# Conformer convolution and state-space mixer block with routed mixture of experts

A Trainium2 kernel in raw Bass, and a series of changes to it. Each change is traced through the code, then its result is given.

The kernel runs a convolution branch and a state-space branch over 320 tokens, projects them back, and then routes each token to two of 32 experts. Every engine has its own program in one block, and counted semaphores order the engines. In the expert phase the Pool gathers up to 64 token rows into `gat[b]`. The tensor engine transposes and multiplies them, the scalar and vector engines form `hid[b]` and `yo[b]`, and the Pool scatters `yo[b]` to DRAM, with two buffers alternating by `b`. If an expert has more than `CAP` tokens, an overflow branch makes four more passes over all experts with the single buffers of index 0 and the `sl_` semaphores.

## The inputs

The reference program's inputs, by name, type and shape:

~~~text
x_prompt: float32 [1, 256, 1024]
x_sample: float32 [8, 8, 1024]
state_conf_conv: float32 [1, 8, 30, 1024]
state_ssm_conv: float32 [1, 8, 3, 1536]
state_ssm: float32 [1, 8, 16, 64, 128]
ln_mix: float32 [1, 1024]
w_in: float32 [1, 1024, 4624]
conf_dw_w: float32 [1, 31, 1024]
conf_dw_b: float32 [1, 1024]
conf_ln_g: float32 [1, 1024]
conf_ln_b: float32 [1, 1024]
ssm_conv_w: float32 [1, 4, 1536]
ssm_conv_b: float32 [1, 1536]
ssm_dt_bias: float32 [1, 16]
ssm_a_log: float32 [1, 16]
ssm_d: float32 [1, 16]
ssm_norm_g: float32 [1, 1024]
w_out: float32 [1, 2048, 1024]
ln_ffn: float32 [1, 1024]
router_group_w: float32 [1, 1024, 4]
router_group_b: float32 [1, 4]
router_expert_w: float32 [1, 4, 1024, 8]
router_expert_b: float32 [1, 4, 8]
expert_w_gate: float32 [1, 32, 1024, 512]
expert_w_up: float32 [1, 32, 1024, 512]
expert_w_down: float32 [1, 32, 512, 1024]
ln_final: float32 [1024]
~~~

## The kernel

This version passes the check below. Parts that the changes do not touch are left out, as marked.

~~~python
from contextlib import ExitStack
import concourse.bass as bass
from concourse import mybir
ALU = mybir.AluOpType
ACT = mybir.ActivationFunctionType
AX = mybir.AxisListType
F32 = mybir.dt.float32
I32 = mybir.dt.int32
P = 128
D = 1024
KD = D // P
TP = 256
NB, TB = 8, 8
TS = NB * TB
T = TP + TS
TILES = [(0, 128), (128, 128), (256, 64)]
NC = D // P
KW = 31
HIST = KW - 1
SW = 4
SH = SW - 1
H, HD, NS, G = 16, 64, 128, 2
XBC = D + 2 * G * NS
XC_N = XBC // P
C_UA, C_UB, C_Z, C_X, C_DT = 0, D, 2 * D, 3 * D, 3 * D + XBC
SEQ_W = HIST + TB
U_W = HIST + TP + NB * SEQ_W
XSEQ_W = SH + TB
X_W = SH + TP + NB * XSEQ_W
EPS = 1e-6
NE, EG, NG = 32, 8, 4
FE = 512
CAP = 64
MAXPASS = T // CAP
BIG = 8192.0
R = 6
UNIT = 4096
UNITS = ["ub0", "ua0", "ub1", "ua1", "x0", "x1", "x2", "z0", "z1", "o0", "o1", "o2", "o3"]
N_MIX = len(UNITS)
R_DWB, R_LNG, R_LNB, R_NG, N_PAR = KW, KW + 1, KW + 2, KW + 3, KW + 4
# ... lines 41 to 83 left out
JOBS = bank_jobs()
J = {name: n for n, (name, _) in enumerate(JOBS)}
RANK = {}
# ... lines 87 to 89 left out
def build(nc, A, O):
    hn_dram = nc.dram_tensor("hn_scratch", (T, D), F32).ap()
    ye_dram = nc.dram_tensor("ye_scratch", (T * 4, D // 2), F32).ap()
    with ExitStack() as ctx:
        def sb(name, shape, dt=F32):
            return ctx.enter_context(nc.sbuf_tensor(name, shape, dt))
        sems = {}
        def S(name):
            if name not in sems:
                sems[name] = ctx.enter_context(nc.semaphore("s_" + name))
            return sems[name]
        bank = [ctx.enter_context(nc.psum_tensor(f"bank{i}", [P, 512], F32)) for i in range(8)]
# ... lines 102 to 169 left out
        hn = xcf[:, 0:3 * D].rearrange("p (r d) -> p r d", r=3)
        gat = [rb[0:CAP, D * b:D * b + D] for b in range(2)]
        xgt = [ra[:, 2560 + 512 * b:3072 + 512 * b].rearrange("p (k s) -> p k s", k=KD) for b in range(2)]
        hidt = [ra[:, 3584 + 256 * b:3840 + 256 * b].rearrange("p (k s) -> p k s", k=4) for b in range(2)]
        sil = [zf[0:CAP, 512 * b:512 * b + 512] for b in range(2)]
        hid = [zf[0:CAP, 1024 + 512 * b:1536 + 512 * b] for b in range(2)]
        yo = [yf[:, 512 * b:512 * b + 512] for b in range(2)]
        wr = zf[:, 2048:2048 + KD * 36].rearrange("p (k n) -> p k n", k=KD)
        rbias = zf[:, 2336:2372]
        gfin = vf[:, 0:D]
        at = [4096]
        def moe(n):
            at[0] += n
            assert at[0] <= NC * U_W + KD * T
            return ra[:, at[0] - n:at[0]]
        r3 = lambda t: t.rearrange("p (r n) -> p r n", r=3)
        lg = r3(moe(3 * 36))
        e1, e2, aa, pos = (r3(moe(3 * NE)) for _ in range(4))
        og, sg4, t4 = (r3(moe(3 * NG)) for _ in range(3))
        le, o1, o2, s8, t8 = (r3(moe(3 * EG)) for _ in range(5))
        t32 = r3(moe(3 * NE))
        cols = moe(3 * 16).rearrange("p (n r) -> p n r", r=3)
        val = [moe(3 * 3 * NE).rearrange("p (r c e) -> p r c e", r=3, c=3) for _ in range(2)]
        osel = moe(3 * 2 * P).rearrange("p (r w s) -> p r w s", r=3, w=2)
        slotno = moe(P)
        desc4, desc8, tokid, halfrow = moe(NG), moe(EG), moe(3), moe(1)
        cnt, wsl = moe(NE), moe(NE + 1)
        gidx = moe(NE + 1).bitcast(I32)
        sidx = moe(NE + 1).bitcast(I32)
        gcur = [moe(1).bitcast(I32) for _ in range(2)]
        scur = [moe(1).bitcast(I32) for _ in range(2)]
        mcount = moe(1).bitcast(I32)
        wait_word = moe(6)
        M_SSUM, M_G1, M_M1, M_M2, M_E, M_R, M_W1, M_W2, M_S1, M_S2, M_T = range(11)
        def toks(r):
            return slice(TILES[r][0], TILES[r][0] + TILES[r][1])
        def bc(ap, shape):
            return ap.to_broadcast(shape)
        def wait(eng, sem, value):
            if isinstance(value, int) and value <= 0:
                return
            eng.wait_ge(sem, value)
        def wait_apart(eng, sem, value):
            eng.wait_ge(S("ident"), 1)
            eng.wait_ge(sem, value)
        filled = S("filled")
        free = {"act": S("act_read"), "dve": S("dve_read")}
        def take(pe, *name):
            n = J[name]
            if n >= 8:
                pe.wait_ge(free[JOBS[n - 8][1]], RANK[n - 8] + 1)
            return bank[n % 8]
        def got(eng, *name):
            eng.wait_ge(filled, J[name] + 1)
            return bank[J[name] % 8]
        def read_of(name):
            n = J[name]
            return free[JOBS[n][1]], RANK[n] + 1
        def after_read(eng, *name):
            eng.wait_ge(*read_of(name))
        ring_in = [S(f"ring_in{s}") for s in range(R)]
        def landed(eng, unit):
            n = UNITS.index(unit)
            eng.wait_ge(ring_in[n % R], 16 * (n // R + 1))
            return ring[:, n % R, :]
        slot_pre = [len([n for n in range(N_MIX) if n % R == s]) for s in range(R)]
        u_slot = [(N_MIX + m) % R for m in range(R)]
        ctx.enter_context(nc.allow_non_contiguous_dma(reason="small parameters and state rows"))
        block = ctx.enter_context(nc.Block())
        w_in = A["w_in"][0].rearrange("(p k) c -> p k c", k=KD)
        w_out = A["w_out"][0].rearrange("(c p) n -> p c n", p=P)
        def expert_src(m, e):
            w = [A["expert_w_gate"], A["expert_w_up"], A["expert_w_down"]][m % 3]
            v = w[0, bass.ds(e, 1)].rearrange("e a b -> (e a) b")
            return v.rearrange("(p k) f -> p (k f)", p=P)
        @block.sync
        def _(sp_):
            for r, (t0, n) in enumerate(TILES):
                src = A["x_prompt"][0, t0:t0 + n, :] if r < 2 else A["x_sample"].rearrange("b t d -> (b t) d")
                sp_.dma_start(xt[0:n, r, :], src).then_inc(S("x_in"), 16)
            last = {"ub0": ("in", "a", 3), "ua0": ("in", "a", 3), "ub1": ("in", "a", 7), "ua1": ("in", "a", 7),
                    "x0": ("in", "x", 3), "x1": ("in", "x", 7), "x2": ("in", "x", 11),
                    "z0": ("in", "z", 3), "z1": ("in", "z", 7)}
            col = {"ub": C_UB, "ua": C_UA, "x": C_X, "z": C_Z}
            def slot_free(n):
                if n >= R:
                    old = UNITS[n - R]
                    if old == "o3":
                        sp_.wait_ge(filled, J[("outs",)] + 1)
                    elif old[0] == "o":
                        sp_.wait_ge(S("wo_used"), int(old[1]) + 1)
                    else:
                        sp_.wait_ge(filled, J[last[old]] + 1)
            for n, unit in enumerate(UNITS):
                slot_free(n)
                kind, i = unit[:-1], int(unit[-1])
                if kind == "o":
                    dst, src = ring[:, n % R, :].rearrange("p (c n) -> p c n", c=4), w_out[:, 4 * i:4 * i + 4, :]
                else:
                    c0 = col[kind] + 512 * i
                    dst, src = ring[:, n % R, :].rearrange("p (k c) -> p k c", k=KD), w_in[:, :, c0:c0 + 512]
                sp_.dma_start(dst, src).then_inc(ring_in[n % R], 16)
            for m in range(R):
                slot_free(N_MIX + m)
                sp_.dma_start(ring[:, u_slot[m], :], expert_src(m, m // 3)).then_inc(ring_in[u_slot[m]], 16)
            with sp_.Fori(1, NE // 2) as i:
                for m in range(R):
                    b = m // 3
                    sp_.wait_ge(S("gu_done") if m % 3 < 2 else S("dn_done"), 2 * i + b - 1)
                    sp_.dma_start(ring[:, u_slot[m], :], expert_src(m, 2 * i + b)).then_inc(ring_in[u_slot[m]], 16)
            sp_.wait_ge(S("count_ready"), 1)
            over = sp_.value_load(mcount[0:1, 0:1], min_val=0, max_val=T)
            with sp_.If(over > CAP):
                sp_.wait_ge(S("dn_done"), NE)
                with sp_.Fori(0, MAXPASS - 1) as q:
                    with sp_.Fori(0, NE) as e:
                        sp_.wait_ge(S("sl_next"), q * NE + e + 1)
                        for m in range(3):
                            sp_.dma_start(ring[:, m, :], expert_src(m, e)).then_inc(S("sl_w"), 16)
            sp_.wait_ge(S("ye_all"), 1)
            sp_.wait_ge(S("dn_done"), NE)
            ye_tok = ye_dram.rearrange("(t c) n -> t (c n)", c=4)
            for r, (t0, n) in enumerate(TILES):
                sp_.dma_start(ring[0:n, r, 0:2 * D], ye_tok[t0:t0 + n, :]).then_inc(S("ye_in"), 16)
            for r, (t0, n) in enumerate(TILES):
                sp_.wait_ge(S("y_final"), r + 1)
                dst = O["y_prompt"][0, t0:t0 + n, :] if r < 2 else O["y_sample"].rearrange("b t d -> (b t) d")
                sp_.dma_start(dst, xt[0:n, r, :]).then_inc(S("y_out"), 16)
            sp_.wait_ge(S("y_out"), 48)
        @block.gpsimd
        def _(pool):
            own = [0]
            def link(ins):
                own[0] += 1
                ins.then_inc(S("pool_own"), 1)
                pool.wait_ge(S("pool_own"), own[0])
            pool.memset(rst[:, :], 1.0)
            link(pool.memset(ssq[:, :], 0.0))
            pool.memset(ssq[:, 7:8], EPS).then_inc(S("eps"), 1)
            for m in (ident, before, later):
                pool.memset(m[:, :], 0.0)
            for m in (tri, ones, trib, laterb, bmask):
# ... lines 312 to 314 left out
            sel = lambda o, pat, op, fill, base, cm: pool.affine_select(
                out=o, in_=o, compare_op=op, fill=fill, base=base, pattern=pat, channel_multiplier=cm)
            sel(ident[:, :], [[-1, P]], ALU.not_equal, 1.0, 0, 1).then_inc(S("ident"), 1)
            sel(tri[:, :], [[1, P]], ALU.is_ge, 0.0, 0, -1)
            sel(later[:, :], [[1, P]], ALU.is_ge, 1.0, 0, -1)
# ... lines 320 to 346 left out
            for k in range(1, KW):
                link(pool.tensor_tensor(tmp4, u_seq[:, :, :, k:k + TB], w4(par, k, NC), ALU.mult))
                ins = pool.tensor_tensor(acc, acc, tmp4, ALU.add)
                if k < KW - 1:
                    link(ins)
                else:
                    ins.then_inc(S("conv_s"), 1)
            pool.wait_ge(S("conv_s"), 1)
# ... lines 355 to 361 left out
            for k in range(1, SW):
                link(pool.tensor_tensor(tmp4, xb_seq[:, :, :, k:k + TB], w4(spar, k, XC_N), ALU.mult))
                ins = pool.tensor_tensor(acc, acc, tmp4, ALU.add)
                if k < SW - 1:
                    link(ins)
                else:
                    ins.then_inc(S("xconv_s"), 1)
            pool.wait_ge(S("xconv_s"), 1)
            def h0_load(c):
                for b in range(NB):
                    pool.dma_start(h0[c % 4][:, b, :], A["state_ssm"][0, b, 2 * c:2 * c + 2].rearrange(
                        "h p n -> (h p) n")).then_inc(S(f"h0_in{c % 4}"), 16)
# ... lines 374 to 394 left out
            for r, (t0, n) in enumerate(TILES):
                src = A["x_prompt"][0, t0:t0 + n, :] if r < 2 else A["x_sample"].rearrange("b t d -> (b t) d")
                pool.dma_start(xt[0:n, r, :], src).then_inc(S("x_again"), 16)
            pool.wait_ge(S("gated"), 1)
# ... lines 399 to 404 left out
            pool.dma_start(rbias[:, 0:NG], A["router_group_b"].to_broadcast([P, NG])).then_inc(S("wr_in"), 16)
            pool.dma_start(rbias[:, NG:], A["router_expert_b"].rearrange("a g e -> a (g e)").to_broadcast([P, NE]))\
                .then_inc(S("wr_in"), 16)
            pool.wait_ge(S("y_done"), 1)
            pool.iota(slotno[:, :].rearrange("p (a s) -> p a s", a=2), [[0, 2], [1, CAP]], base=0,
                      channel_multiplier=0, allow_small_or_imprecise_dtypes=True)
            pool.iota(desc4, [[-1, NG]], base=NG, channel_multiplier=0, allow_small_or_imprecise_dtypes=True)
            pool.iota(desc8, [[-1, EG]], base=EG, channel_multiplier=0, allow_small_or_imprecise_dtypes=True)
            pool.iota(tokid, [[P, 3]], base=0, channel_multiplier=1, allow_small_or_imprecise_dtypes=True)
            link(pool.memset(halfrow, 2 * BIG))
            link(pool.memset(halfrow[CAP:P, :], 2 * BIG + 1))
            pool.memset(gidx, int(BIG))
            for b in range(2):
                pool.memset(gat[b], 0.0)
            pool.memset(sidx, int(2 * BIG)).then_inc(S("rconst"), 1)
            pool.wait_ge(S("hn_out"), 48)
            pool.wait_ge(S("idx"), 1)
            def carry_wait(w):
                pool.tensor_tensor(wait_word[:, w:w + 1], halfrow, halfrow, ALU.add)
            def gather_dma(b):
                pool.indirect_dma_start(gat[b], None, hn_dram[:, :],
                                        bass.IndirectOffsetOnAxis(ap=gcur[b][0:CAP, 0:1], axis=0),
                                        bounds_check=T - 1, oob_is_err=False).then_inc(S(f"gath{b}"), 16)
            def scatter_dma(b, sem):
                pool.indirect_dma_start(ye_dram[:, :], bass.IndirectOffsetOnAxis(ap=scur[b][:, 0:1], axis=0),
                                        yo[b], None, bounds_check=4 * T - 1, oob_is_err=False)\
                    .then_inc(sem, 16)
            pool.tensor_copy(gcur[0], gidx[:, 0:1]).then_inc(S("cur"), 1)
            pool.wait_ge(S("cur"), 1)
            gather_dma(0)
            def expert(i, b):
                e = 2 * i + b
                wait(pool, S("xg_T"), e)
                pool.tensor_copy(gcur[1 - b], gidx[:, bass.ds(e + 1, 1)])
                wait(pool, S(f"scat{b}"), 16 * i)
                pool.tensor_copy(scur[b], sidx[:, bass.ds(e, 1)]).then_inc(S("cur"), 1)
                pool.wait_ge(S("cur"), e + 2)
                carry_wait(0)
                gather_dma(1 - b)
                pool.wait_ge(S("yo"), e + 1)
                carry_wait(1)
                scatter_dma(b, S(f"scat{b}"))
            for b in range(2):
                expert(0, b)
            with pool.Fori(1, NE // 2) as i:
                for b in range(2):
                    expert(i, b)
            pool.wait_ge(S("gath0"), 16 * (NE // 2 + 1))
            for b in range(2):
                pool.wait_ge(S(f"scat{b}"), 16 * NE // 2)
            over = pool.value_load(mcount[0:1, 0:1], min_val=0, max_val=T)
            with pool.If(over > CAP):
                pool.memset(gat[0], 0.0).then_inc(S("sl_next"), 1)
                with pool.Fori(0, MAXPASS - 1) as q:
                    pool.wait_ge(S("sl_idx"), q + 1)
                    carry_wait(2)
                    with pool.Fori(0, NE) as e:
                        n = q * NE + e
                        pool.tensor_copy(gcur[0], gidx[:, bass.ds(e, 1)]).then_inc(S("sl_cur"), 1)
                        pool.tensor_copy(scur[0], sidx[:, bass.ds(e, 1)]).then_inc(S("sl_cur"), 1)
                        pool.wait_ge(S("sl_cur"), 2 * n + 2)
                        carry_wait(3)
                        pool.indirect_dma_start(gat[0], None, hn_dram[:, :],
                                                bass.IndirectOffsetOnAxis(ap=gcur[0][0:CAP, 0:1], axis=0),
                                                bounds_check=T - 1, oob_is_err=False).then_inc(S("sl_g"), 16)
                        pool.wait_ge(S("sl_y"), n + 1)
                        carry_wait(4)
                        scatter_dma(0, S("sl_sc"))
                        pool.wait_ge(S("sl_sc"), 16 * (n + 1))
                        carry_wait(5)
                        pool.memset(gcur[1], 0).then_inc(S("sl_next"), 1)
            pool.memset(gat[0], 0.0).then_inc(S("ye_all"), 1)
            pool.wait_ge(S("hp_out"), 16)
            for k in range(4):
                pool.wait_ge(S(f"h0_out{k}"), 2 * 16 * NB)
        @block.tensor
        def _(pe):
            pe.wait_ge(S("ident"), 1)
            for r, (t0, n) in enumerate(TILES):
                pe.wait_ge(S("xn"), r + 1)
                for q in range(2):
                    pt = take(pe, "xt", r, q)
                    for k in range(4):
                        ins = pe.transpose(pt[:, P * k:P * k + n], xt[0:n, r, 4 * q + k:D:KD], ident[0:n, 0:n])
                    ins.then_inc(filled, 1)
            pe.wait_ge(S("par_in"), 16 * 11)
            pt = take(pe, "par")
            for c in range(NC):
                ins = pe.transpose(pt[:, N_PAR * c:N_PAR * (c + 1)], pst[:, P * c:P * c + P],
                                   ident[0:N_PAR, 0:N_PAR])
            ins.then_inc(filled, 1)
            pt = take(pe, "spar")
            for c in range(XC_N):
                pe.transpose(pt[:, 5 * c:5 * c + 5], sst[:, P * c:P * c + P], ident[0:5, 0:5])
                ins = pe.transpose(pt[:, 60 + 24 * c:84 + 24 * c], sstate[:, P * c:P * c + P], ident[0:24, 0:24])
            ins.then_inc(filled, 1)
            for h in range(2):
                for q in range(2):
                    pt = take(pe, "cst", h, q)
                    for c in range(4):
                        cc = 4 * q + c
                        ins = pe.transpose(pt[:, 120 * c:120 * c + 120], cstate[h][:, P * cc:P * cc + P],
                                           ident[0:120, 0:120])
                    ins.then_inc(filled, 1)
            pe.wait_ge(*read_of(("xt", 2, 1)))
            def project(name, unit, c):
                pt = take(pe, *name)
                if unit is None:
                    w, m = wdt, H
                else:
                    w, m = landed(pe, unit).rearrange("p (k c) -> p k c", k=KD)[:, :, P * c:P * c + P], P
                for k in range(KD):
                    ins = pe.matmul(pt[0:m, 0:T], w[:, k, :], ht[:, k, :], start=k == 0, stop=k == KD - 1)
                ins.then_inc(filled, 1)
# ... lines 519 to 523 left out
            for c in range(XC_N):
                project(("in", "x", c), f"x{c // 4}", c % 4)
                if c == 0:
                    after_read(pe, "in", "dt", 0)
                    pt = take(pe, "dtT")
                    for r, (t0, n) in enumerate(TILES):
                        ins = pe.transpose(pt[0:n, H * r:H * r + H], dtr[:, t0:t0 + n], ident[0:H, 0:H])
                    ins.then_inc(filled, 1)
                if c == 1:
# ... lines 533 to 678 left out
            for c in range(2 * NC):
# ... lines 680 to 682 left out
                if c == NC:
                    pe.wait_ge(S("y_done"), 1)
                mix = vv[:, c, :] if c < NC else yt[:, c - NC, :]
                last = c == 2 * NC - 1
                for r in range(2):
# ... lines 688 to 699 left out
            for r, (t0, n) in enumerate(TILES):
                pe.wait_ge(S("hn"), r + 1)
                for q in range(2):
                    pt = take(pe, "h2", r, q)
                    for k in range(4):
                        ins = pe.transpose(pt[:, P * k:P * k + n], hn[0:n, r, 4 * q + k:D:KD], ident[0:n, 0:n])
                    ins.then_inc(filled, 1)
            pe.wait_ge(S("wr_in"), 16 * 7)
# ... lines 708 to 716 left out
            for r in range(4):
                for rr in range(min(r, 2) + 1):
                    m = before if rr == r else ones
                    ins = pe.matmul(pt[:, NE * r:NE * r + NE], m[:, :], aa[:, rr, :],
                                    start=rr == 0, stop=rr == min(r, 2))
            ins.then_inc(filled, 1)
            def slot_values(pt):
                for n_, (r, w) in enumerate([(r, w) for r in range(3) for w in range(2)]):
                    n = TILES[r][1]
                    ins = pe.matmul(pt[:, 0:3 * NE], osel[0:n, r, w, :],
                                    val[w][0:n, r, :, :].rearrange("p c e -> p (c e)"), start=n_ == 0, stop=n_ == 5)
                return ins
            pe.wait_ge(S("osel"), 1)
            slot_values(take(pe, "slots")).then_inc(filled, 1)
            after_read(pe, "slots")
            pe.wait_ge(free["act"], len([1 for _, who in JOBS if who == "act"]))
            def tokens_T(b):
                for k in range(KD):
                    ins = pe.transpose(bank[2 + b][:, CAP * k:CAP * k + CAP], gat[b][:, k:D:KD], ident[0:CAP, 0:CAP])
                return ins
            def carry_wait(b):
                pe.transpose(bank[2 + b][:, 0:P], ident[:, :], ident[:, :])
            def gate_up(b, wg, wu):
                for k in range(KD):
                    st = dict(start=k == 0, stop=k == KD - 1)
                    pe.matmul(bank[b][0:CAP, :], xgt[b][:, k, :], wg[:, FE * k:FE * k + FE], **st)
                    ins = pe.matmul(bank[b][CAP:P, :], xgt[b][:, k, :], wu[:, FE * k:FE * k + FE], **st)
                return ins
            def hidden_T(b):
                for k in range(4):
                    ins = pe.transpose(bank[4 + b][:, CAP * k:CAP * k + CAP], hid[b][:, k:FE:4], ident[0:CAP, 0:CAP])
                return ins
            def down(b, wd):
                for k in range(4):
                    for q in range(2):
                        ins = pe.matmul(bank[6 + b][CAP * q:CAP * q + CAP, :], hidt[b][:, k, :],
                                        wd[:, D * k + 512 * q:D * k + 512 * q + 512], start=k == 0, stop=k == 3)
                return ins
            pe.wait_ge(S("gath0"), 16)
            tokens_T(0).then_inc(S("xg_T"), 1)
            def expert(i, b):
                e = 2 * i + b
                m = [u_slot[3 * b + j] for j in range(3)]
                for j in range(2):
                    pe.wait_ge(ring_in[m[j]], 16 * (slot_pre[m[j]] + 1) + 16 * i)
                pe.wait_ge(S("xgt"), e + 1)
                wait(pe, S("hid"), e - 1)
                gate_up(b, ring[:, m[0], :], ring[:, m[1], :]).then_inc(S("gu_done"), 1)
                pe.wait_ge(S(f"gath{1 - b}"), 16 * (i + 1 + b))
                wait(pe, S("xgt"), e)
                carry_wait(1 - b)
                tokens_T(1 - b).then_inc(S("xg_T"), 1)
                wait_apart(pe, S("hid"), e + 1)
                wait(pe, S("hidt"), e - 1)
                hidden_T(b).then_inc(S("hid_T"), 1)
                pe.wait_ge(ring_in[m[2]], 16 * (slot_pre[m[2]] + 1) + 16 * i)
                pe.wait_ge(S("hidt"), e + 1)
                wait(pe, S("yo"), e - 1)
                down(b, ring[:, m[2], :]).then_inc(S("dn_done"), 1)
            for b in range(2):
                expert(0, b)
            with pe.Fori(1, NE // 2) as i:
                for b in range(2):
                    expert(i, b)
            over = pe.value_load(mcount[0:1, 0:1], min_val=0, max_val=T)
            with pe.If(over > CAP):
                pe.wait_ge(S("xgt"), NE + 1)
                pe.wait_ge(S("yo"), NE)
                with pe.Fori(0, MAXPASS - 1) as q:
                    pe.wait_ge(S("sl_osel"), q + 1)
                    slot_values(bank[0]).then_inc(S("sl_slots"), 1)
                    wait_apart(pe, S("sl_idx"), q + 1)
                    with pe.Fori(0, NE) as e:
                        n = q * NE + e
                        pe.wait_ge(S("sl_g"), 16 * (n + 1))
                        carry_wait(0)
                        tokens_T(0).then_inc(S("sl_xT"), 1)
                        pe.wait_ge(S("sl_x"), n + 1)
                        pe.wait_ge(S("sl_w"), 48 * (n + 1))
                        gate_up(0, ring[:, 0, :], ring[:, 1, :]).then_inc(S("sl_gu"), 1)
                        wait_apart(pe, S("sl_hid"), n + 1)
                        hidden_T(0).then_inc(S("sl_hT"), 1)
                        pe.wait_ge(S("sl_hidt"), n + 1)
                        down(0, ring[:, 2, :]).then_inc(S("sl_dn"), 1)
        @block.scalar
        def _(act):
            ld = lambda dst, src, sem="par_in": act.dma_start(dst, src).then_inc(S(sem), 16)
            ld(pst[0:KW, :], A["conf_dw_w"][0])
            for row, name in ((R_DWB, "conf_dw_b"), (R_LNG, "conf_ln_g"), (R_LNB, "conf_ln_b"), (R_NG, "ssm_norm_g")):
                ld(pst[row:row + 1, :], A[name])
# ... lines 807 to 856 left out
            def rows_out(dst, pt, q):
                act.activation(dst[:, 512 * q:512 * q + 512], pt[0:dst.shape[0], :], ACT.Copy)\
                    .then_inc(free["act"], 1)
# ... lines 860 to 949 left out
            def rms_rows(sem_in, sem_sq, sem_rt):
                for r, (t0, n) in enumerate(TILES):
                    act.wait_ge(sem_in, r + 1)
                    act.activation(yf[0:n, D:2 * D], xt[0:n, r, :], ACT.Square, accum_out=ssq[0:n, r:r + 1])\
                        .then_inc(sem_sq, 1)
                    act.wait_ge(sem_sq, r + 1)
                act.activation(rst[:, 0:3], ssq[:, 0:3], ACT.Sqrt, scale=1.0 / D, bias=ssq[:, 7:8]).then_inc(sem_rt, 1)
# ... lines 957 to 965 left out
            def expert(i, b):
                e = 2 * i + b
                act.wait_ge(S("gu_done"), e + 1)
                wait(act, S("hid"), e - 1)
                act.activation(sil[b], bank[b][0:CAP, :], ACT.Silu).then_inc(S("sil"), 1)
                act.wait_ge(S("hid_T"), e + 1)
                wait(act, S("dn_done"), e - 1)
                act.activation(hidt[b], bank[4 + b][:, 0:4 * CAP].rearrange("p (k s) -> p k s", k=4), ACT.Copy)\
                    .then_inc(S("hidt"), 1)
            for b in range(2):
# ... lines 976 to 979 left out
            over = act.value_load(mcount[0:1, 0:1], min_val=0, max_val=T)
            with act.If(over > CAP):
                with act.Fori(0, MAXPASS - 1) as q:
                    with act.Fori(0, NE) as e:
                        n = q * NE + e
                        act.wait_ge(S("sl_gu"), n + 1)
                        act.activation(sil[0], bank[0][0:CAP, :], ACT.Silu).then_inc(S("sl_sil"), 1)
                        act.wait_ge(S("sl_hT"), n + 1)
                        act.activation(hidt[0], bank[4][:, 0:4 * CAP].rearrange("p (k s) -> p k s", k=4), ACT.Copy)\
                            .then_inc(S("sl_hidt"), 1)
            rms_rows(S("x3"), S("sq3"), S("rt3"))
# ... lines 991 to 993 left out
        def _(dve):
            own = [0]
            def link(ins):
                own[0] += 1
                ins.then_inc(S("dve_own"), 1)
                dve.wait_ge(S("dve_own"), own[0])
# ... lines 1000 to 1014 left out
            def conv(src, dst, w, bias_row, taps, chunks, ready, sem, step):
                n = 0
                for c0 in range(0, chunks, 2):
                    ready(c0 + 1)
                    for k in range(taps):
                        for c in (c0, c0 + 1):
                            v, o = src[:, c, k:k + TP], dst[:, c, 0:TP]
                            if k == 0:
                                ins = dve.tensor_scalar(o, v, w[:, c, 0:1], w[:, c, bias_row:bias_row + 1],
                                                        ALU.mult, ALU.add)
                            else:
                                dve.wait_ge(step, n if k == taps - 1 and c > c0 else n - 1)
                                ins = stt(o, v, w[:, c, k:k + 1], o, ALU.mult, ALU.add)
                            if k < taps - 1:
                                ins.then_inc(step, 1)
                                n += 1
                            else:
                                ins.then_inc(sem, 1)
            after_read(dve, "par")
            conv(u, vv, par, R_DWB, KW, NC, lambda c: dve.wait_ge(S("glu"), c + 1), S("conv"), S("tap"))
            after_read(dve, "dtT")
# ... lines 1036 to 1065 left out
            for r, (t0, n) in enumerate(TILES):
                sg, m_tri = (seg, tri) if r < 2 else (segs, trib)
                for q in range(2):
                    pt = got(dve, "xT", r, q)
# ... lines 1070 to 1192 left out
            def col(n):
                return cols[:, n, :]
            def wide(n, w):
                return bc(cols[:, n, :].unsqueeze(2), [P, 3, w])
            def first_max(vals, w, mx, out, desc, tmp_):
                link(dve.tensor_reduce(col(mx), vals, AX.X, ALU.max))
                link(tt_(tmp_, vals, wide(mx, w), ALU.is_equal))
                link(tt_(tmp_, tmp_, bc(desc.unsqueeze(1), [P, 3, w]), ALU.mult))
                link(dve.tensor_reduce(col(M_T), tmp_, AX.X, ALU.max))
                link(tt_(out, tmp_, wide(M_T, w), ALU.is_equal))
# ... lines 1203 to 1240 left out
            for w, (ee, mw) in enumerate(((e1, M_W1), (e2, M_W2))):
                link(dve.tensor_scalar(col(M_T), tokid.unsqueeze(1)[:, 0, :], -BIG, None, ALU.add))
                tt_(val[w][:, :, 0, :], ee, wide(M_T, NE), ALU.mult)
                link(dve.tensor_scalar(col(M_E), tokid, 2.0, float(w) - BIG, ALU.mult, ALU.add))
                tt_(val[w][:, :, 1, :], ee, wide(M_E, NE), ALU.mult)
                link(tt_(val[w][:, :, 2, :], ee, wide(mw, NE), ALU.mult))
            def slot_select():
                for r in range(3):
                    for w, m in enumerate((M_S1, M_S2)):
                        ins = dve.tensor_scalar(osel[:, r, w, :], slotno, cols[:, m, r:r + 1], None, ALU.is_equal)
                return ins
            def slot_indices(pt):
                dve.tensor_scalar(gidx[:, 0:NE], pt[:, 0:NE], BIG, None, ALU.add)
                dve.tensor_scalar(sidx[:, 0:NE], pt[:, NE:2 * NE], 2.0, halfrow, ALU.mult, ALU.add)
                return dve.tensor_copy(wsl[:, 0:NE], pt[:, 2 * NE:3 * NE])
            slot_select().then_inc(S("osel"), 1)
# ... lines 1257 to 1259 left out
            def tokens(b):
                return tt_(xgt[b], bank[2 + b][:, :].rearrange("p (k s) -> p k s", k=KD),
                           bc(lnffn[:, :].unsqueeze(2), [P, KD, CAP]), ALU.mult)
            dve.wait_ge(S("xg_T"), 1)
            tokens(0).then_inc(S("xgt"), 1)
            def expert(i, b):
                e = 2 * i + b
                dve.wait_ge(S("sil"), e + 1)
                wait(dve, S("hid_T"), e - 1)
                tt_(hid[b], sil[b], bank[b][CAP:P, :], ALU.mult).then_inc(S("hid"), 1)
                dve.wait_ge(S("xg_T"), e + 2)
                wait(dve, S("gu_done"), e)
                tokens(1 - b).then_inc(S("xgt"), 1)
                dve.wait_ge(S("dn_done"), e + 1)
                wait(dve, S(f"scat{b}"), 16 * i)
                dve.tensor_scalar(yo[b], bank[6 + b][:, :], wsl[:, bass.ds(e, 1)], None, ALU.mult)\
                    .then_inc(S("yo"), 1)
            for b in range(2):
                expert(0, b)
            with dve.Fori(1, NE // 2) as i:
                for b in range(2):
                    expert(i, b)
            over = dve.value_load(mcount[0:1, 0:1], min_val=0, max_val=T)
            with dve.If(over > CAP):
                dve.wait_ge(S("scat0"), 16 * NE // 2)
                with dve.Fori(0, MAXPASS - 1) as q:
                    dve.wait_ge(S("sl_next"), q * NE + 1)
                    for m in (M_S1, M_S2):
                        ins = dve.tensor_scalar(col(m), col(m), -float(CAP), None, ALU.add)
                    ins.then_inc(S("sl_own"), 1)
                    dve.wait_ge(S("sl_own"), q + 1)
                    slot_select().then_inc(S("sl_osel"), 1)
                    dve.wait_ge(S("sl_slots"), q + 1)
                    slot_indices(bank[0]).then_inc(S("sl_idx"), 1)
                    wait_apart(dve, S("sl_idx"), q + 1)
                    with dve.Fori(0, NE) as e:
                        n = q * NE + e
                        dve.wait_ge(S("sl_xT"), n + 1)
                        tokens(0).then_inc(S("sl_x"), 1)
                        dve.wait_ge(S("sl_sil"), n + 1)
                        tt_(hid[0], sil[0], bank[0][CAP:P, :], ALU.mult).then_inc(S("sl_hid"), 1)
                        dve.wait_ge(S("sl_dn"), n + 1)
                        dve.tensor_scalar(yo[0], bank[6][:, :], wsl[:, bass.ds(e, 1)], None, ALU.mult)\
                            .then_inc(S("sl_y"), 1)
            dve.wait_ge(S("ye_in"), 48)
            for r, (t0, n) in enumerate(TILES):
# ... lines 1306 to 1313 left out
_INS = ["x_prompt", "x_sample", "state_conf_conv", "state_ssm_conv", "state_ssm", "ln_mix", "w_in", "conf_dw_w",
# ... lines 1315 to 1317 left out
_OUTS = [("y_prompt", (1, TP, D)), ("y_sample", (NB, TB, D)), ("new_conf_conv_prompt", (1, 1, HIST, D)),
# ... lines 1319 to 1321 left out
def kernel(**inputs):
# ... lines 1323 to 1327 left out
    for name in _INS:
        a = _np.ascontiguousarray(inputs[name])
        arrays[f"in_{name}"] = a
        ins[name] = nc.dram_tensor(f"in_{name}", a.shape, mybir.dt.from_np(a.dtype), kind="ExternalInput").ap()
    for name, shape in _OUTS:
        outs[name] = nc.dram_tensor(f"out_{name}", shape, F32, kind="ExternalOutput").ap()
# ... lines 1334 to 1337 left out
~~~

## The check

Each version is built for the chip and then run in the instruction-level simulator with its race detector on. The run must end, and the outputs must be finite and agree with the reference within bounds. A version can fail by a data race (a PSUM bank conflict among them), a semaphore race, a deadlock, NaN or inf, wrong values, a read of memory that it has not written, or a refusal by the build. The simulator fills memory that was never written with NaN and refuses most reads of bytes that still belong to an earlier tile.

## Change 1, to the kernel above

~~~diff
--- before.py
+++ after.py
@@ -199,7 +199,7 @@
         gcur = [moe(1).bitcast(I32) for _ in range(2)]
         scur = [moe(1).bitcast(I32) for _ in range(2)]
         mcount = moe(1).bitcast(I32)
-        wait_word = moe(6)
+        wait_word = moe(1)
         M_SSUM, M_G1, M_M1, M_M2, M_E, M_R, M_W1, M_W2, M_S1, M_S2, M_T = range(11)
         def toks(r):
             return slice(TILES[r][0], TILES[r][0] + TILES[r][1])
@@ -419,8 +419,8 @@
             pool.memset(sidx, int(2 * BIG)).then_inc(S("rconst"), 1)
             pool.wait_ge(S("hn_out"), 48)
             pool.wait_ge(S("idx"), 1)
-            def carry_wait(w):
-                pool.tensor_tensor(wait_word[:, w:w + 1], halfrow, halfrow, ALU.add)
+            def carry_wait():
+                pool.tensor_tensor(wait_word, halfrow, halfrow, ALU.add)
             def gather_dma(b):
                 pool.indirect_dma_start(gat[b], None, hn_dram[:, :],
                                         bass.IndirectOffsetOnAxis(ap=gcur[b][0:CAP, 0:1], axis=0),
@@ -439,10 +439,10 @@
                 wait(pool, S(f"scat{b}"), 16 * i)
                 pool.tensor_copy(scur[b], sidx[:, bass.ds(e, 1)]).then_inc(S("cur"), 1)
                 pool.wait_ge(S("cur"), e + 2)
-                carry_wait(0)
+                carry_wait()
                 gather_dma(1 - b)
                 pool.wait_ge(S("yo"), e + 1)
-                carry_wait(1)
+                carry_wait()
                 scatter_dma(b, S(f"scat{b}"))
             for b in range(2):
                 expert(0, b)
@@ -457,21 +457,21 @@
                 pool.memset(gat[0], 0.0).then_inc(S("sl_next"), 1)
                 with pool.Fori(0, MAXPASS - 1) as q:
                     pool.wait_ge(S("sl_idx"), q + 1)
-                    carry_wait(2)
+                    carry_wait()
                     with pool.Fori(0, NE) as e:
                         n = q * NE + e
                         pool.tensor_copy(gcur[0], gidx[:, bass.ds(e, 1)]).then_inc(S("sl_cur"), 1)
                         pool.tensor_copy(scur[0], sidx[:, bass.ds(e, 1)]).then_inc(S("sl_cur"), 1)
                         pool.wait_ge(S("sl_cur"), 2 * n + 2)
-                        carry_wait(3)
+                        carry_wait()
                         pool.indirect_dma_start(gat[0], None, hn_dram[:, :],
                                                 bass.IndirectOffsetOnAxis(ap=gcur[0][0:CAP, 0:1], axis=0),
                                                 bounds_check=T - 1, oob_is_err=False).then_inc(S("sl_g"), 16)
                         pool.wait_ge(S("sl_y"), n + 1)
-                        carry_wait(4)
+                        carry_wait()
                         scatter_dma(0, S("sl_sc"))
                         pool.wait_ge(S("sl_sc"), 16 * (n + 1))
-                        carry_wait(5)
+                        carry_wait()
                         pool.memset(gcur[1], 0).then_inc(S("sl_next"), 1)
             pool.memset(gat[0], 0.0).then_inc(S("ye_all"), 1)
             pool.wait_ge(S("hp_out"), 16)
~~~

The change shrinks `wait_word` from six columns to one and has every pool `carry_wait` call write that same column. Two things are to be checked: whether the two `carry_wait` writes of `wait_word` inside one `expert` call are ordered one after the other, and whether those in the `sl_` loop, including from one iteration to the next, are ordered likewise.

Inside `expert`, the copy into `scur[b]` raises `cur`, and `pool.wait_ge(S("cur"), e + 2)` covers that copy. The first `carry_wait()` is issued after this wait, and its `tensor_tensor` increments nothing. Then come `gather_dma(1 - b)`, `pool.wait_ge(S("yo"), e + 1)` and the second `carry_wait()`, which writes the same single column of `wait_word`. At expert 0 the `yo` count leads back through `xg_T` to `gath1`, hence to the gather. That the gather was issued shows that `cur` had reached 2. It does not show that the `tensor_tensor` in front of it had completed. The second write is therefore ordered behind the Pool's instructions through the `scur[0]` copy, but not behind the first write: a write-after-write race on `wait_word`.

In the `sl_` loop the same gap lies across the gather and across the scatter. From one iteration to the next within a pass the writes are ordered, because two later copies raise `sl_cur` to 2n + 2 before the next write.

Both writes store `halfrow` plus `halfrow`, so a chip would keep the same value; the ordering rule of the check is what breaks.

Verdict: it fails with a data race.

Result: the version failed with a data race.

~~~text
RaceCondition: Single-core race (core 0)
WRITE(region_a) without proper synchronization with prior op WRITE(region_a) which is Pool instruction #282, but this WRITE is only synchronized with Pool instructions through #281.
Prior Instruction I-591 :  PL TensorTensor wait:S[s_cur]>=2 out=[dt.float32@region_a_set+6512:[[7280, 128], [1, 1]]] in=[dt.float32@region_a_set+6375:[[7280, 128], [1, 1]], dt.float32@region_a_set+6375:[[7280, 128], [1, 1]]] op=AluOpType.add 
Current Instruction I-596 :  PL TensorTensor wait:S[s_yo]>=1 out=[dt.float32@region_a_set+6512:[[7280, 128], [1, 1]]] in=[dt.float32@region_a_set+6375:[[7280, 128], [1, 1]], dt.float32@region_a_set+6375:[[7280, 128], [1, 1]]] op=AluOpType.add 
~~~

## Change 2, to the kernel above

~~~diff
--- before.py
+++ after.py
@@ -283,7 +283,7 @@
                 sp_.wait_ge(S("dn_done"), NE)
                 with sp_.Fori(0, MAXPASS - 1) as q:
                     with sp_.Fori(0, NE) as e:
-                        sp_.wait_ge(S("sl_next"), q * NE + e + 1)
+                        sp_.wait_ge(S("sl_next"), 16 * (q * NE + e + 1))
                         for m in range(3):
                             sp_.dma_start(ring[:, m, :], expert_src(m, e)).then_inc(S("sl_w"), 16)
             sp_.wait_ge(S("ye_all"), 1)
@@ -411,16 +411,14 @@
             pool.iota(desc4, [[-1, NG]], base=NG, channel_multiplier=0, allow_small_or_imprecise_dtypes=True)
             pool.iota(desc8, [[-1, EG]], base=EG, channel_multiplier=0, allow_small_or_imprecise_dtypes=True)
             pool.iota(tokid, [[P, 3]], base=0, channel_multiplier=1, allow_small_or_imprecise_dtypes=True)
-            link(pool.memset(halfrow, 2 * BIG))
-            link(pool.memset(halfrow[CAP:P, :], 2 * BIG + 1))
+            pool.memset(halfrow[0:CAP, :], 2 * BIG)
+            pool.memset(halfrow[CAP:P, :], 2 * BIG + 1)
             pool.memset(gidx, int(BIG))
             for b in range(2):
                 pool.memset(gat[b], 0.0)
             pool.memset(sidx, int(2 * BIG)).then_inc(S("rconst"), 1)
             pool.wait_ge(S("hn_out"), 48)
             pool.wait_ge(S("idx"), 1)
-            def carry_wait(w):
-                pool.tensor_tensor(wait_word[:, w:w + 1], halfrow, halfrow, ALU.add)
             def gather_dma(b):
                 pool.indirect_dma_start(gat[b], None, hn_dram[:, :],
                                         bass.IndirectOffsetOnAxis(ap=gcur[b][0:CAP, 0:1], axis=0),
@@ -439,10 +437,8 @@
                 wait(pool, S(f"scat{b}"), 16 * i)
                 pool.tensor_copy(scur[b], sidx[:, bass.ds(e, 1)]).then_inc(S("cur"), 1)
                 pool.wait_ge(S("cur"), e + 2)
-                carry_wait(0)
                 gather_dma(1 - b)
                 pool.wait_ge(S("yo"), e + 1)
-                carry_wait(1)
                 scatter_dma(b, S(f"scat{b}"))
             for b in range(2):
                 expert(0, b)
@@ -454,25 +450,20 @@
                 pool.wait_ge(S(f"scat{b}"), 16 * NE // 2)
             over = pool.value_load(mcount[0:1, 0:1], min_val=0, max_val=T)
             with pool.If(over > CAP):
-                pool.memset(gat[0], 0.0).then_inc(S("sl_next"), 1)
+                pool.memset(gat[0], 0.0).then_inc(S("sl_next"), 16)
                 with pool.Fori(0, MAXPASS - 1) as q:
                     pool.wait_ge(S("sl_idx"), q + 1)
-                    carry_wait(2)
                     with pool.Fori(0, NE) as e:
                         n = q * NE + e
                         pool.tensor_copy(gcur[0], gidx[:, bass.ds(e, 1)]).then_inc(S("sl_cur"), 1)
                         pool.tensor_copy(scur[0], sidx[:, bass.ds(e, 1)]).then_inc(S("sl_cur"), 1)
                         pool.wait_ge(S("sl_cur"), 2 * n + 2)
-                        carry_wait(3)
                         pool.indirect_dma_start(gat[0], None, hn_dram[:, :],
                                                 bass.IndirectOffsetOnAxis(ap=gcur[0][0:CAP, 0:1], axis=0),
                                                 bounds_check=T - 1, oob_is_err=False).then_inc(S("sl_g"), 16)
                         pool.wait_ge(S("sl_y"), n + 1)
-                        carry_wait(4)
-                        scatter_dma(0, S("sl_sc"))
-                        pool.wait_ge(S("sl_sc"), 16 * (n + 1))
-                        carry_wait(5)
-                        pool.memset(gcur[1], 0).then_inc(S("sl_next"), 1)
+                        scatter_dma(0, S("sl_next"))
+                        pool.wait_ge(S("sl_next"), 16 * (n + 2))
             pool.memset(gat[0], 0.0).then_inc(S("ye_all"), 1)
             pool.wait_ge(S("hp_out"), 16)
             for k in range(4):
@@ -734,8 +725,6 @@
                 for k in range(KD):
                     ins = pe.transpose(bank[2 + b][:, CAP * k:CAP * k + CAP], gat[b][:, k:D:KD], ident[0:CAP, 0:CAP])
                 return ins
-            def carry_wait(b):
-                pe.transpose(bank[2 + b][:, 0:P], ident[:, :], ident[:, :])
             def gate_up(b, wg, wu):
                 for k in range(KD):
                     st = dict(start=k == 0, stop=k == KD - 1)
@@ -764,9 +753,8 @@
                 gate_up(b, ring[:, m[0], :], ring[:, m[1], :]).then_inc(S("gu_done"), 1)
                 pe.wait_ge(S(f"gath{1 - b}"), 16 * (i + 1 + b))
                 wait(pe, S("xgt"), e)
-                carry_wait(1 - b)
                 tokens_T(1 - b).then_inc(S("xg_T"), 1)
-                wait_apart(pe, S("hid"), e + 1)
+                pe.wait_ge(S("hid"), e + 1)
                 wait(pe, S("hidt"), e - 1)
                 hidden_T(b).then_inc(S("hid_T"), 1)
                 pe.wait_ge(ring_in[m[2]], 16 * (slot_pre[m[2]] + 1) + 16 * i)
@@ -785,16 +773,15 @@
                 with pe.Fori(0, MAXPASS - 1) as q:
                     pe.wait_ge(S("sl_osel"), q + 1)
                     slot_values(bank[0]).then_inc(S("sl_slots"), 1)
-                    wait_apart(pe, S("sl_idx"), q + 1)
+                    pe.wait_ge(S("sl_idx"), q + 1)
                     with pe.Fori(0, NE) as e:
                         n = q * NE + e
                         pe.wait_ge(S("sl_g"), 16 * (n + 1))
-                        carry_wait(0)
                         tokens_T(0).then_inc(S("sl_xT"), 1)
                         pe.wait_ge(S("sl_x"), n + 1)
                         pe.wait_ge(S("sl_w"), 48 * (n + 1))
                         gate_up(0, ring[:, 0, :], ring[:, 1, :]).then_inc(S("sl_gu"), 1)
-                        wait_apart(pe, S("sl_hid"), n + 1)
+                        pe.wait_ge(S("sl_hid"), n + 1)
                         hidden_T(0).then_inc(S("sl_hT"), 1)
                         pe.wait_ge(S("sl_hidt"), n + 1)
                         down(0, ring[:, 2, :]).then_inc(S("sl_dn"), 1)
~~~

The change drops both `carry_wait` helpers and the tensor engine's `wait_apart` calls, unlinks the `halfrow` memsets, and lets the overflow scatter raise `sl_next` by 16. Two things are to be checked: whether each `sl_next` wait, on `sp_`, `pool` and `dve`, names the count for the event it needs, and whether `tokens_T` and `hidden_T` read `gat` and `hid` only after their producers finish.

The `memset` of `gat[0]` raises `sl_next` by 16 and each scatter adds 16, so the count is 16(n + 2) once scatter n has landed. `sp_` waits for 16(n + 1) and `pool` for 16(n + 2), which match. `dve` keeps `q * NE + 1`: 33 on the second pass, where the first pass ends at 528, so that count is too low. On the tensor engine the `gath` waits of 16(i + 1 + b) and the `hid` wait of e + 1 still precede the transposes.

The overflow branch comes after the routing setup, and the setup breaks first. The `iota` of `tokid` covers 128 partitions, so Q7 core 4 writes 64–79. `pool.memset(halfrow[CAP:P, :], 2 * BIG + 1)` starts at partition 64 and, counted from there, gives 64–79 to core 0. The Trainium skill, "GPSIMD Engine Reference", says a core starts the next instruction when its own share is done. With both `link` calls gone no wait separates the two, so core 0 can write those partitions while core 4 is still writing them. The columns differ, but the hazard goes by partition.

Verdict: it fails with a data race.

Result: the version failed with a data race.

~~~text
RaceCondition: Serialization hazard (Pool instruction with Q7 core 4 writing SBUF partitions 64-79 then Pool instruction with Q7 core 0 writing SBUF partitions 64-79): the earlier instruction is Pool instruction #271 and engine Pool is only synchronized with Pool instructions through #128 when the current instruction issues; two Q7 cores both reading, or both writing, the same 16 SBUF partitions at the same time can corrupt data and hang the Pool engine (seen on trn2 hardware). Make the Pool engine wait for the earlier instruction's completion before it issues the current one.
Earlier instruction:
I-574 :  PL Iota out=[dt.float32@region_a_set+6372:[[7280, 128], [1, 3]]] pattern=[[128, 3]] base=0 channel_multiplier=1 
Current instruction:
[cut]
~~~

## Change 3, to the kernel above

~~~diff
--- before.py
+++ after.py
@@ -199,7 +199,6 @@
         gcur = [moe(1).bitcast(I32) for _ in range(2)]
         scur = [moe(1).bitcast(I32) for _ in range(2)]
         mcount = moe(1).bitcast(I32)
-        wait_word = moe(6)
         M_SSUM, M_G1, M_M1, M_M2, M_E, M_R, M_W1, M_W2, M_S1, M_S2, M_T = range(11)
         def toks(r):
             return slice(TILES[r][0], TILES[r][0] + TILES[r][1])
@@ -209,9 +208,8 @@
             if isinstance(value, int) and value <= 0:
                 return
             eng.wait_ge(sem, value)
-        def wait_apart(eng, sem, value):
+        def settle(eng):
             eng.wait_ge(S("ident"), 1)
-            eng.wait_ge(sem, value)
         filled = S("filled")
         free = {"act": S("act_read"), "dve": S("dve_read")}
         def take(pe, *name):
@@ -419,8 +417,6 @@
             pool.memset(sidx, int(2 * BIG)).then_inc(S("rconst"), 1)
             pool.wait_ge(S("hn_out"), 48)
             pool.wait_ge(S("idx"), 1)
-            def carry_wait(w):
-                pool.tensor_tensor(wait_word[:, w:w + 1], halfrow, halfrow, ALU.add)
             def gather_dma(b):
                 pool.indirect_dma_start(gat[b], None, hn_dram[:, :],
                                         bass.IndirectOffsetOnAxis(ap=gcur[b][0:CAP, 0:1], axis=0),
@@ -439,10 +435,8 @@
                 wait(pool, S(f"scat{b}"), 16 * i)
                 pool.tensor_copy(scur[b], sidx[:, bass.ds(e, 1)]).then_inc(S("cur"), 1)
                 pool.wait_ge(S("cur"), e + 2)
-                carry_wait(0)
                 gather_dma(1 - b)
                 pool.wait_ge(S("yo"), e + 1)
-                carry_wait(1)
                 scatter_dma(b, S(f"scat{b}"))
             for b in range(2):
                 expert(0, b)
@@ -457,21 +451,18 @@
                 pool.memset(gat[0], 0.0).then_inc(S("sl_next"), 1)
                 with pool.Fori(0, MAXPASS - 1) as q:
                     pool.wait_ge(S("sl_idx"), q + 1)
-                    carry_wait(2)
+                    settle(pool)
                     with pool.Fori(0, NE) as e:
                         n = q * NE + e
                         pool.tensor_copy(gcur[0], gidx[:, bass.ds(e, 1)]).then_inc(S("sl_cur"), 1)
                         pool.tensor_copy(scur[0], sidx[:, bass.ds(e, 1)]).then_inc(S("sl_cur"), 1)
                         pool.wait_ge(S("sl_cur"), 2 * n + 2)
-                        carry_wait(3)
                         pool.indirect_dma_start(gat[0], None, hn_dram[:, :],
                                                 bass.IndirectOffsetOnAxis(ap=gcur[0][0:CAP, 0:1], axis=0),
                                                 bounds_check=T - 1, oob_is_err=False).then_inc(S("sl_g"), 16)
                         pool.wait_ge(S("sl_y"), n + 1)
-                        carry_wait(4)
                         scatter_dma(0, S("sl_sc"))
                         pool.wait_ge(S("sl_sc"), 16 * (n + 1))
-                        carry_wait(5)
                         pool.memset(gcur[1], 0).then_inc(S("sl_next"), 1)
             pool.memset(gat[0], 0.0).then_inc(S("ye_all"), 1)
             pool.wait_ge(S("hp_out"), 16)
@@ -731,11 +722,10 @@
             after_read(pe, "slots")
             pe.wait_ge(free["act"], len([1 for _, who in JOBS if who == "act"]))
             def tokens_T(b):
+                settle(pe)
                 for k in range(KD):
                     ins = pe.transpose(bank[2 + b][:, CAP * k:CAP * k + CAP], gat[b][:, k:D:KD], ident[0:CAP, 0:CAP])
                 return ins
-            def carry_wait(b):
-                pe.transpose(bank[2 + b][:, 0:P], ident[:, :], ident[:, :])
             def gate_up(b, wg, wu):
                 for k in range(KD):
                     st = dict(start=k == 0, stop=k == KD - 1)
@@ -743,6 +733,7 @@
                     ins = pe.matmul(bank[b][CAP:P, :], xgt[b][:, k, :], wu[:, FE * k:FE * k + FE], **st)
                 return ins
             def hidden_T(b):
+                settle(pe)
                 for k in range(4):
                     ins = pe.transpose(bank[4 + b][:, CAP * k:CAP * k + CAP], hid[b][:, k:FE:4], ident[0:CAP, 0:CAP])
                 return ins
@@ -764,9 +755,8 @@
                 gate_up(b, ring[:, m[0], :], ring[:, m[1], :]).then_inc(S("gu_done"), 1)
                 pe.wait_ge(S(f"gath{1 - b}"), 16 * (i + 1 + b))
                 wait(pe, S("xgt"), e)
-                carry_wait(1 - b)
                 tokens_T(1 - b).then_inc(S("xg_T"), 1)
-                wait_apart(pe, S("hid"), e + 1)
+                pe.wait_ge(S("hid"), e + 1)
                 wait(pe, S("hidt"), e - 1)
                 hidden_T(b).then_inc(S("hid_T"), 1)
                 pe.wait_ge(ring_in[m[2]], 16 * (slot_pre[m[2]] + 1) + 16 * i)
@@ -785,16 +775,16 @@
                 with pe.Fori(0, MAXPASS - 1) as q:
                     pe.wait_ge(S("sl_osel"), q + 1)
                     slot_values(bank[0]).then_inc(S("sl_slots"), 1)
-                    wait_apart(pe, S("sl_idx"), q + 1)
+                    pe.wait_ge(S("sl_idx"), q + 1)
+                    settle(pe)
                     with pe.Fori(0, NE) as e:
                         n = q * NE + e
                         pe.wait_ge(S("sl_g"), 16 * (n + 1))
-                        carry_wait(0)
                         tokens_T(0).then_inc(S("sl_xT"), 1)
                         pe.wait_ge(S("sl_x"), n + 1)
                         pe.wait_ge(S("sl_w"), 48 * (n + 1))
                         gate_up(0, ring[:, 0, :], ring[:, 1, :]).then_inc(S("sl_gu"), 1)
-                        wait_apart(pe, S("sl_hid"), n + 1)
+                        pe.wait_ge(S("sl_hid"), n + 1)
                         hidden_T(0).then_inc(S("sl_hT"), 1)
                         pe.wait_ge(S("sl_hidt"), n + 1)
                         down(0, ring[:, 2, :]).then_inc(S("sl_dn"), 1)
@@ -1291,7 +1281,8 @@
                     slot_select().then_inc(S("sl_osel"), 1)
                     dve.wait_ge(S("sl_slots"), q + 1)
                     slot_indices(bank[0]).then_inc(S("sl_idx"), 1)
-                    wait_apart(dve, S("sl_idx"), q + 1)
+                    dve.wait_ge(S("sl_idx"), q + 1)
+                    settle(dve)
                     with dve.Fori(0, NE) as e:
                         n = q * NE + e
                         dve.wait_ge(S("sl_xT"), n + 1)
~~~

The change removes `wait_word`, both `carry_wait` helpers and `wait_apart`, leaving plain waits, with a `settle` wait on `ident` added at several places. Two things are to be checked: whether `tokens_T` and `hidden_T` read `gat` and `hid` only after the gather and the `hid` write complete, and whether `gather_dma` and `scatter_dma` read `gcur`, `scur` and `yo` only after these are written.

Each gather adds 16 to `gath0` or `gath1` when it lands. `tokens_T(1 - b)` stands behind 16(i + 1 + b): i + 1 gathers into `gat[1]` for b = 0, and i + 2 into `gat[0]` for b = 1, the initial one included. The Pool holds the next gather into a buffer behind `xg_T`, so the count belongs to one gather. `settle(pe)` only waits again for `ident` at 1. The product into `hid[b]` adds 1 per expert, and `pe.wait_ge(S("hid"), e + 1)` precedes `hidden_T(b)`. In overflow the counts are 16(n + 1) on `sl_g` and n + 1 on `sl_hid`.

`cur` is 1 after the first copy and e + 2 after expert e's `scur[b]` copy. The `gcur[1 - b]` copy is issued just before it. The Trainium skill, "TensorE: Matmul & The Clock Gate", calls GPSIMD strict FIFO per Q7, so the wait for e + 2 covers both copies. `yo` at e + 1 precedes the scatter. In overflow, `sl_cur` at 2n + 2 and `sl_y` at n + 1 do the same.

Verdict: it passes the check.

Result: the version passed the check.

## Change 4, to the kernel above

~~~diff
--- before.py
+++ after.py
@@ -467,11 +467,9 @@
                         pool.indirect_dma_start(gat[0], None, hn_dram[:, :],
                                                 bass.IndirectOffsetOnAxis(ap=gcur[0][0:CAP, 0:1], axis=0),
                                                 bounds_check=T - 1, oob_is_err=False).then_inc(S("sl_g"), 16)
-                        pool.wait_ge(S("sl_y"), n + 1)
-                        carry_wait(4)
+                        wait_apart(pool, S("sl_y"), n + 1)
                         scatter_dma(0, S("sl_sc"))
-                        pool.wait_ge(S("sl_sc"), 16 * (n + 1))
-                        carry_wait(5)
+                        wait_apart(pool, S("sl_sc"), 16 * (n + 1))
                         pool.memset(gcur[1], 0).then_inc(S("sl_next"), 1)
             pool.memset(gat[0], 0.0).then_inc(S("ye_all"), 1)
             pool.wait_ge(S("hp_out"), 16)
~~~

In the pool's overflow loop, the change replaces the waits on `sl_y` and `sl_sc`, each followed by `carry_wait`, with `wait_apart` calls. Two things are to be checked: whether `scatter_dma(0, S("sl_sc"))` reads `yo[0]` only after the vector engine's write of it completes, and whether the `gcur[1]` memset raises `sl_next`, and `scur[0]` is rewritten, only after that scatter lands.

`dve.tensor_scalar(yo[0], bank[6][:, :], wsl[:, bass.ds(e, 1)], None, ALU.mult)` adds 1 to `sl_y` once for each n = 32q + e. `wait_apart(pool, S("sl_y"), n + 1)` first waits for `ident` at 1, which the Pool raised during setup, and then for n + 1. Scatter n is therefore issued after write n of `yo[0]` has completed. Write n + 1 cannot overtake it: that write waits for `sl_dn` at n + 2, which needs gather n + 1, and the Pool issues that gather only after its wait on `sl_sc` for scatter n.

Each scatter adds 16 to `sl_sc`, and only one is in flight at a time, so 16(n + 1) means that scatter n has landed in full. The `gcur[1]` memset follows this wait on the Pool, so it raises `sl_next` to n + 2 after the landing, the first 1 being from the memset of `gat[0]`. The next `pool.tensor_copy(scur[0], ...)` comes later still. The removed writes went to columns 4 and 5 of `wait_word` and raised no semaphore.

Verdict: it passes the check.

Result: the version passed the check.

## Change 5, to the kernel above

~~~diff
--- before.py
+++ after.py
@@ -438,11 +438,9 @@
                 pool.tensor_copy(gcur[1 - b], gidx[:, bass.ds(e + 1, 1)])
                 wait(pool, S(f"scat{b}"), 16 * i)
                 pool.tensor_copy(scur[b], sidx[:, bass.ds(e, 1)]).then_inc(S("cur"), 1)
-                pool.wait_ge(S("cur"), e + 2)
-                carry_wait(0)
+                wait_apart(pool, S("cur"), e + 2)
                 gather_dma(1 - b)
-                pool.wait_ge(S("yo"), e + 1)
-                carry_wait(1)
+                wait_apart(pool, S("yo"), e + 1)
                 scatter_dma(b, S(f"scat{b}"))
             for b in range(2):
                 expert(0, b)
~~~

In the pool's `expert`, the change replaces the waits on `cur` and `yo`, each followed by `carry_wait`, with `wait_apart` calls. Two things are to be checked: whether `gather_dma(1 - b)` reads `gcur[1 - b]` only after the `tensor_copy` into it completes, and whether `scatter_dma` reads `yo[b]` and `scur[b]` only after both are written for expert `e`.

The first copy into `gcur[0]` raises `cur` to 1, and expert e's copy into `scur[b]` raises it to e + 2. The copy into `gcur[1 - b]` has no increment but stands ahead of the `scur[b]` copy. Both span 128 partitions, so each Q7 core does its 16 partitions of the first before those of the second. An instruction completes only when all eight cores are done, so `wait_apart(pool, S("cur"), e + 2)` covers both copies before `gather_dma(1 - b)` is issued. Its extra wait, on `ident` at 1, was satisfied in the setup.

The vector engine's write of `yo[b]` adds 1 to `yo` per expert, so e + 1 names expert e's write. The scatter comes after that wait, and `scur[b]` was already covered by `cur`. Neither operand is overwritten early: the Pool's copy into `scur[b]` and the vector engine's write of `yo[b]` both wait for `scat{b}` at 16i, the full count of the i earlier scatters from that buffer. The removed writes to columns 0 and 1 of `wait_word` raised no semaphore.

Verdict: it passes the check.

Result: the version passed the check.
